# A change to a kernel

A Trainium2 kernel in raw Bass. Each change is traced through the code before it is run; then its result is given, and at the end why.

## The inputs

From the reference program:

~~~python
D_MODEL = 1024
BATCH = 1
SEQ = 256
DEPTH = 1
DEC_BATCH = 1
DEC_SEQ = 1024
PAST_LEN = 128
SSD_D_INNER = 1024
SSD_HEAD_DIM = 64
SSD_N_HEADS = SSD_D_INNER // SSD_HEAD_DIM
SSD_N_GROUPS = 2
SSD_D_STATE = 64
SSD_CONV = 5
SSD_CHUNK = 128
SSD_CONV_DIM = SSD_D_INNER + 2 * SSD_N_GROUPS * SSD_D_STATE
ATTN_HEADS = 8
ATTN_HEAD_DIM = 64
ATTN_V_DIM = 2 * ATTN_HEAD_DIM
ATTN_QK_WIDTH = ATTN_HEADS * 2 * ATTN_HEAD_DIM
ATTN_V_WIDTH = ATTN_HEADS * ATTN_V_DIM
Q_BLOCK = 128
REL_BUCKETS = 32
REL_MAX_DIST = 128
PEER_N_KEYS = 128
PEER_N_EXPERTS = PEER_N_KEYS * PEER_N_KEYS
PEER_HEADS = 8
PEER_D_KEY = 128
PEER_TOPK = 16
PEER_TOKEN_BLOCK = 128
IN_WIDTH = SSD_D_INNER + SSD_CONV_DIM + 2 * SSD_N_HEADS + 2 * ATTN_QK_WIDTH + ATTN_V_WIDTH + 2 * D_MODEL
EPS = 1e-6
kernel_name = "hybrid_ssd_diffattn_peer_encoder"
~~~

The reference program's inputs, by name, type and shape:

~~~text
x_prompt: float32 [1, 256, 1024]
x_sample: float32 [1, 1024, 1024]
rel_bias: float32 [32, 8]
norm1_gain: float32 [1, 1024]
w_in: float32 [1, 1024, 7456]
conv_w: float32 [1, 5, 1, 1280]
conv_b: float32 [1, 1280]
dt_bias_f: float32 [1, 16]
dt_bias_b: float32 [1, 16]
a_log_f: float32 [1, 16]
a_log_b: float32 [1, 16]
d_skip: float32 [1, 16]
ssd_norm_gain: float32 [1, 1024]
w_ssd_proj: float32 [1, 1024, 1024]
q_norm_gain: float32 [1, 64]
k_norm_gain: float32 [1, 64]
lambda_q1: float32 [1, 64]
lambda_k1: float32 [1, 64]
lambda_q2: float32 [1, 64]
lambda_k2: float32 [1, 64]
subln_gain: float32 [1, 128]
w_attn_proj: float32 [1, 1024, 1024]
w_out: float32 [1, 1024, 1024]
norm2_gain: float32 [1, 1024]
peer_w_q: float32 [1, 1024, 1024]
peer_sub_keys: float32 [1, 2, 128, 64]
peer_u: float32 [1, 16384, 1024]
peer_v: float32 [1, 16384, 1024]
~~~

## The kernel

This version passes the check below. Parts that the changes do not touch are left out, as marked.

~~~python
import math
from contextlib import ExitStack
import concourse.bass as bass
from concourse import mybir
F32 = mybir.dt.float32
U32 = mybir.dt.uint32
ALU = mybir.AluOpType
ACT = mybir.ActivationFunctionType
AX = mybir.AxisListType
P = 128
D = 1024
DC = D // P
PROMPT, SAMPLE = 256, 1024
T = PROMPT + SAMPLE
TB = T // P
SEQS = ((0, PROMPT), (PROMPT, SAMPLE))
SPANS = ((0, 512), (512, 512), (1024, 256))
EPS = 1e-6
# ... lines 19 to 21 left out
CONV_TILES = 10
ROW_Z, ROW_XBC, ROW_Q, ROW_K, ROW_GS, ROW_GA = 0, 1024, 2304, 3328, 4352, 5376
# ... lines 24 to 29 stand in the diff
        self.eng, self.sem, self.n = eng, sem, base
    def step(self, ins):
        ins.then_inc(self.sem, 1)
        self.n += 1
# ... lines 34 to 38 left out
class Consts:
# ... lines 40 to 44 left out
    def software_semaphore(self, name):
        return self.nc.alloc_semaphore(name=name)
# ... lines 47 to 68 left out
def project(nc, c, x, gain1, w_feat, w_v, w_dt, feat, v_tok, dt_tok):
    with ExitStack() as ctx:
        sb = lambda n, s, d=F32: ctx.enter_context(nc.sbuf_tensor(n, s, d))
        sem = c.semaphore
        FR = mybir.dt.float32r
        PASSES = ((0, 0), (0, 1), (1, 0))
        x_in = [sb(f"x_in{b}", [P, D]) for b in range(2)]
# ... lines 76 to 78 left out
        ms, rt = sb("ms", [P, 2]), sb("rt", [P, 2])
        xt = [sb(f"xt{q}", [P, 4, P]) for q in range(2)]
        xn = [sb(f"xn{j}", [P, DC, T], FR) for j in range(2)]
# ... lines 82 to 87 left out
        turned = [ctx.enter_context(nc.psum_tensor(f"turned{b}", [P, 4, P], F32)) for b in range(2)]
        acc = [ctx.enter_context(nc.psum_tensor(f"proj_acc{b}", [P, 3, 512], F32)) for b in range(2)]
        g1_in = sem("p_g1_in")
        x_loaded = [sem(f"p_x_loaded{b}") for b in range(2)]
        sq_done, rt_done, rc_done = sem("p_sq_done"), sem("p_rt_done"), sem("p_rc_done")
        ms_done, x_scaled, x_turned = sem("p_ms_done"), sem("p_x_scaled"), sem("p_x_turned")
        xt_done, x_hi, x_lo = sem("p_xt_done"), sem("p_x_hi"), sem("p_x_lo")
        raw_in = [sem(f"p_raw_in{b}") for b in range(2)]
        w_hi, w_lo = sem("p_w_hi"), sem("p_w_lo")
# ... lines 97 to 99 left out
        stored = [c.software_semaphore(f"p_stored{b}") for b in range(2)]
        HALF = PROJ_TILES // 2
        accf = [a.rearrange("p a b -> p (a b)") for a in acc]
# ... lines 103 to 309 left out
def ssd(nc, c, feat, dt_tok, conv_w, conv_b, vec32, d_col, gain, yn_feat):
    QUADS, C4 = 4, 4 * SSD_HD
    EB = 4
# ... lines 313 to 316 left out
    for t0, n in SEQS:
        lo, hi = t0 // P, (t0 + n) // P
        steps += [(lo + j, hi - 1 - j) for j in range(hi - lo - 1)]
    NS = len(steps)
    EARLY = (2, 5)
    with ExitStack() as ctx:
        sb = lambda n, s, d=F32: ctx.enter_context(nc.sbuf_tensor(n, s, d))
        ps = lambda n, s: ctx.enter_context(nc.psum_tensor(n, s, F32))
        sem = c.semaphore
        upto, since = sb("upto", [P, P]), sb("since", [P, P])
        after, before = sb("after", [P, P]), sb("before", [P, P])
# ... lines 328 to 347 left out
        x_tok = sb("x_tok", [P, TB, C4])
# ... lines 349 to 358 left out
        py = [ps(f"py{b}", [P, 512]) for b in range(2)]
# ... lines 360 to 365 left out
        x_in, z_in = sem("s_x_in"), sem("s_z_in")
        quad_done, conv_done, silu_done = sem("s_quad_done"), sem("s_conv_done"), sem("s_silu_done")
        x_turned, x_tok_done = sem("s_x_turned"), sem("s_x_tok_done")
# ... lines 369 to 375 left out
        sq_done, sum_done, root_done = sem("s_sq_done"), sem("s_sum_done"), sem("s_root_done")
# ... lines 377 to 755 left out
def attention(nc, c, feat, v_tok, rel_bias, bucket_hot, q_gain, k_gain, lam_vecs, sub_gain, o_feat):
# ... lines 757 to 761 left out
    for t0, n in SEQS:
# ... lines 763 to 776 left out
    EB = 3
    with ExitStack() as ctx:
        sb = lambda n, s, d=F32: ctx.enter_context(nc.sbuf_tensor(n, s, d))
        ps = lambda n, s: ctx.enter_context(nc.psum_tensor(n, s, F32))
        sem = c.semaphore
# ... lines 782 to 789 left out
        FR = mybir.dt.float32r
        pick = sb("pick", [P, 16, P])
# ... lines 792 to 830 left out
        with nc.Block() as block:
# ... lines 832 to 1032 left out
            def _(dve):
# ... lines 1034 to 1053 left out
                def normalise(h):
                    by_block = lambda t: t.rearrange("p (n q) -> p n q", q=P)
                    dve.wait_ge(k_in, 32 * (h + 1))
                    for m in range(2):
                        dve.wait_ge(sc_done[m], NB * h)
                    for r in range(6):
                        t0, tn = SPANS[r % 3]
                        dve.wait_ge(spread, 6 * h + r + 1)
                        if r < 3:
                            parts = [(slice(64 * m, 64 * m + 64), by_block(nq[m][64 * m:64 * m + 64, t0:t0 + tn])[:, :, ::-1])
                                     for m in range(2)]
                        else:
                            parts = [(slice(0, P), by_block(nk[:, t0:t0 + tn]))]
                        for rows, dst in parts:
                            ins = nc.vector.scalar_tensor_tensor(
                                out=dst, in0=by_block(raw[r // 3][rows, t0:t0 + tn]), scalar=(qg, kg)[r // 3][rows, 0:1],
                                in1=by_block(sc[rows, r % 4, 0:tn]), op0=ALU.mult, op1=ALU.mult)
                        ins.then_inc(spread_read, 1)
                PER = 3 * NB
                def head(h, more):
# ... lines 1074 to 1079 left out
                    def add_bias(n):
                        b, keys, at = n % EB, blocks[n][2], blocks[n][3]
# ... lines 1082 to 1091 left out
                    def combine(n):
                        b, keys = n % EB, blocks[n][2]
# ... lines 1094 to 1111 left out
                nc.vector.tensor_scalar(root[0:HEADS, :], scf[0:HEADS, 0:T], 1.0 / (2 * HD), EPS, ALU.mult, ALU.add).then_inc(root_in, 1)
                dve.wait_ge(root_done, 2)
                nc.vector.reciprocal(rinv[0:HEADS, :], root[0:HEADS, :]).then_inc(rinv_done, 1)
                rest_of_rinv(2)
                for r in range(3 * HEADS):
                    h, (t0, tn) = r // 3, SPANS[r % 3]
                    dve.wait_ge(spread, 6 * HEADS + r + 1)
                    ins = nc.vector.scalar_tensor_tensor(out=o_all[:, h, t0:t0 + tn], in0=o_all[:, h, t0:t0 + tn],
                                                         scalar=sg_[:, 0:1], in1=sc[:, r % 4, 0:tn],
                                                         op0=ALU.mult, op1=ALU.mult)
                    ins.then_inc(spread_read, 1)
# ... lines 1123 to 1129 stand in the diff
    with ExitStack() as ctx:
        sb = lambda n, s, d=F32: ctx.enter_context(nc.sbuf_tensor(n, s, d))
        sem = c.semaphore
# ... lines 1133 to 1136 left out
        gate = [sb(f"mx_gate{b}", [P, T]) for b in range(2)]
        wo = sb("mx_wo", [P, DC, D])
        g2 = sb("g2", [P, DC])
        ms, rt = sb("mx_ms", [P, 2]), sb("mx_rt", [P, 2])
        xb = [t[:, 0:D] for t in piece]
        hn = [t[:, 0:D] for t in gate]
        sq = raw[0]
        acc = [ctx.enter_context(nc.psum_tensor(f"mx_acc{b}", [P, 3, 512], F32)) for b in range(2)]
        turned = [ctx.enter_context(nc.psum_tensor(f"mx_turned{b}", [P, 4, P], F32)) for b in range(2)]
        accf = [t.rearrange("p a b -> p (a b)") for t in acc]
# ... lines 1147 to 1151 left out
        src_hi, src_lo, w_hi, w_lo, src_used = (sem(f"m_{n}") for n in ("src_hi", "src_lo", "w_hi", "w_lo", "src_used"))
        tile_done, sig_done, gated = sem("m_tile_done"), sem("m_sig_done"), sem("m_gated")
        x_in = [c.software_semaphore(f"m_x_in{b}") for b in range(2)]
        mixed_done, h_sum, h_done = sem("m_mixed_done"), sem("m_h_sum"), sem("m_h_done")
# ... lines 1156 to 1161 stand in the diff
                def load_piece(k):
                    if k >= 2:
# ... lines 1164 to 1166 left out
                def load_w(n):
                    if n >= 2:
                        sp.wait_ge(w_lo, n - 1)
                    sp.dma_start(raw[n % 2][:], (w_ssd, w_attn)[n // DC][n % DC].rearrange("p c n -> p (c n)")).then_inc(raw_in[n % 2], 16)
                def load_gate(n):
# ... lines 1172 to 1175 left out
                    row = (ROW_GS, ROW_GA)[n // DC] + n % DC * P
                    sp.dma_start(gate[n % 2][:], feat[row:row + P, :]).then_inc(gate_in[n % 2], 16)
# ... lines 1178 to 1185 left out
                sp.dma_start(g2[:], gain2).then_inc(g2_in, 16)
                load_piece(DC)
                load_piece(DC + 1)
                for n in range(2, NT):
                    load_w(n)
                    load_gate(n)
                    if n == 3:
                        sp.dma_start(wo[:], w_out).then_inc(wo_in, 16)
# ... lines 1194 to 1205 stand in the diff
                    pool.wait_ge(src_hi, k + 1)
                    nc.gpsimd.tensor_tensor(src[1][:, k % DC, :], piece[k % 2][:], src[0][:, k % DC, :].bitcast(F32),
                                            ALU.subtract).then_inc(src_lo, 1)
                def part_lo(n):
                    pool.wait_ge(w_hi, n + 1)
                    b = n % 2
                    nc.gpsimd.tensor_tensor(whole(w[b][1]), raw[b][:], whole(w[b][0]).bitcast(F32), ALU.subtract).then_inc(w_lo, 1)
# ... lines 1213 to 1220 left out
                for b in range(2):
                    pool.wait_ge(src_lo, NT)
                    pool.dma_start(xb[b], x[b * P:(b + 1) * P, :]).then_inc(x_in[b], 16)
                with pool.Fori(1, TB // 2) as i:
                    for b in range(2):
                        pool.wait_ge(h_stored[b], 16 * i)
                        pool.wait_ge(hn_done, 2 * i + b - 1)
                        pool.dma_start(xb[b], x[bass.ds((2 * i + b) * P, P), :]).then_inc(x_in[b], 16)
# ... lines 1229 to 1261 left out
            def _(pe):
# ... lines 1263 to 1287 left out
                def turn(n):
                    b = n % 2
                    pe.wait_ge(hn_done, n + 1)
                    for q in range(2):
# ... lines 1292 to 1294 left out
                        last.then_inc(hn_turned, 1)
                for n in range(TB):
                    b = n % 2
                    if n >= 2:
                        pe.wait_ge(h_done, n - 1)
# ... lines 1300 to 1303 left out
                    last.then_inc(h_sum, 1)
# ... lines 1305 to 1308 left out
            def _(dve):
                for n in range(NT):
# ... lines 1311 to 1313 left out
                    if n < DC:
                        nc.vector.tensor_tensor(mixed[:, n, :], accf[n % 2][:, 0:T], g, ALU.mult).then_inc(gated, 1)
                    else:
                        nc.vector.tensor_tensor(g, accf[n % 2][:, 0:T], g, ALU.mult).then_inc(gated, 1)
# ... lines 1318 to 1342 stand in the diff
    CANDS = SPLIT + (TOPK - WIDE) * NARROW
    with ExitStack() as ctx:
        sb = lambda n, s, d=F32: ctx.enter_context(nc.sbuf_tensor(n, s, d))
        ps = lambda n, s: ctx.enter_context(nc.psum_tensor(n, s, F32))
        sem = c.semaphore
# ... lines 1348 to 1362 left out
        pick = [sb(f"r_pick{j}", [P, SLOTS]) for j in range(2)]
        gate = sb("r_gate", [P, PHEADS, TOPK])
        gsum = sb("r_gsum", [P, PHEADS])
# ... lines 1366 to 1375 left out
        shift_done, exp_done, turned, kept, stored = (sem(f"r_{n}") for n in ("shift_done", "exp_done", "turned", "kept", "stored"))
        with nc.Block() as block:
# ... lines 1378 to 1425 left out
            def _(pe):
# ... lines 1427 to 1443 left out
                def turn(n):
# ... lines 1445 to 1449 left out
                    last.then_inc(turned, 1)
# ... lines 1451 to 1462 left out
            def _(dve):
                dve.wait_ge(rank_done, 1)
                PER = 12
                def finish(n):
                    dve.wait_ge(exp_done, n + 1)
                    nc.vector.tensor_reduce(gsum[:], gate[:], AX.X, ALU.add).then_inc(dve_f, 1)
# ... lines 1469 to 1474 stand in the diff
                    links, beats = [0], [0]
                    def beat():
                        beats[0] += 1
                        return nc.vector.memset(pace[:, beats[0] - 1:beats[0]], 0.0)
                    def step(ins):
                        ins.then_inc(dve_q, 1)
                        links[0] += 1
# ... lines 1482 to 1507 left out
                    top16(16, top, topi, psc, cut, lambda: finish(n - 1) if more else None, lambda: beat().then_inc(sc_read, 1))
                    for a0, an, at, bn in ((0, WIDE, 0, TOPK), (WIDE, TOPK - WIDE, SPLIT, NARROW)):
                        nc.vector.tensor_tensor(cand[:, :, at:at + an * bn].rearrange("p h (a b) -> p h a b", a=an),
                                                top[:, 0:8, a0:a0 + an].unsqueeze(3).broadcast_to([P, PHEADS, an, bn]),
                                                top[:, 8:16, 0:bn].unsqueeze(2).broadcast_to([P, PHEADS, an, bn]), ALU.add)
# ... lines 1513 to 1518 stand in the diff
                    settle()
                    posr = pos.rearrange("p h s -> p (h s)")
                    for j, (by, op) in enumerate(((4, ALU.logical_shift_right), (2, ALU.logical_shift_right),
# ... lines 1522 to 1525 left out
                    dve.wait_ge(turned, n)
# ... lines 1527 to 1533 left out
                    nc.vector.tensor_tensor(posf[1][:], posf[1][:], posi[2][:], ALU.add).then_inc(pos_done, 1)
                    dve.wait_ge(pos_done, n + 1)
                    for j in (1, 0):
                        nc.vector.tensor_tensor(hit[j][:], rank[:].unsqueeze(1).broadcast_to([P, SLOTS, TOPK]),
# ... lines 1538 to 1544 stand in the diff
    GRP = 4
    RING = 4
    ROUNDS = P // (GRP * RING)
# ... lines 1548 to 1555 stand in the diff
        second = [sb(f"g_second{b}", [P, GRP, KEYS]) for b in range(RING)]
        out = [sb(f"g_out{b}", [P, KEYS, P]) for b in range(2)]
        acc = [ctx.enter_context(nc.psum_tensor(f"g_acc{b}", [P, GRP, KEYS], F32)) for b in range(RING)]
        r_in, key_done = sem("g_r_in"), sem("g_key_done")
        marked = [sem(f"g_marked{b}") for b in range(RING)]
        neg_done, distance_done, act_marked = sem("g_neg_done"), sem("g_distance_done"), sem("g_act_marked")
        scaled = [sem(f"g_scaled{b}") for b in range(RING)]
        summed = [sem(f"g_summed{b}") for b in range(RING)]
        kept = [sem(f"g_kept{b}") for b in range(RING)]
        stored = [sem(f"g_stored{b}") for b in range(2)]
        with nc.Block() as block:
            @block.gpsimd
            def _(pool):
# ... lines 1569 to 1575 stand in the diff
                        nc.gpsimd.tensor_tensor(second[p][:], second[p][:],
                                                r[:, 2, bass.ds(t, GRP)].unsqueeze(2).broadcast_to([P, GRP, KEYS]),
# ... lines 1578 to 1598 stand in the diff
                        for row, ones in ((1, second), (0, first))[:1 if p == RING - 1 else 2]:
                            ins = nc.vector.tensor_tensor(ones[p][:], key[:].unsqueeze(1).broadcast_to([P, GRP, KEYS]),
                                                          r[:, row, bass.ds(t, GRP)].unsqueeze(2).broadcast_to([P, GRP, KEYS]), ALU.is_equal)
# ... lines 1602 to 1608 stand in the diff
                            pe.wait_ge(scaled[p], n + 1)
                            if p == RING - 1:
# ... lines 1611 to 1617 left out
            def _(act):
                def keep(p, n, b, j):
                    act.wait_ge(summed[p], n + 1)
                    dst = out[b][:, :, bass.ds((j * RING + p) * GRP, GRP)].rearrange("a b t -> a t b")
                    nc.scalar.activation(dst, acc[p][:], ACT.Copy).then_inc(kept[p], 1)
# ... lines 1623 to 1629 left out
                    nc.scalar.activation(act_first[h][:], act_first[h][:], ACT.Relu, scale=-1.0, bias=1.0).then_inc(act_marked, 1)
                act.wait_ge(neg_done, 1)
# ... lines 1632 to 1638 stand in the diff
                            for h in range(2):
                                n = (2 * i + b) * ROUNDS + 2 * j + h
                                act.wait_ge(summed[RING - 1], n)
                                distances(n + 1, 1 - h)
                                for p in range(RING):
# ... lines 1644 to 1678 stand in the diff
                sp.dma_start(u_raw[:], u_exp[0]).then_inc(u_in, 16)
# ... lines 1680 to 1706 stand in the diff
                    act.wait_ge(u_in, 16 * (k + 1))
                    nc.scalar.activation(whole(u[b][0]), u_raw[:], ACT.Copy).then_inc(u_hi, 1)
                def split_v(k, b):
# ... lines 1710 to 1727 stand in the diff
                split_u(0, 0)
                for k in range(DC):
                    act.wait_ge(x_in[k % 2], 16 * (k // 2 + 1))
# ... lines 1731 to 1737 stand in the diff
            @block.gpsimd
            def _(pool):
                def rest_u(k, b):
                    pool.wait_ge(u_hi, k + 1)
                    nc.gpsimd.tensor_tensor(whole(u[b][1]), u_raw[:], whole(u[b][0]).bitcast(F32), ALU.subtract).then_inc(u_lo, 1)
# ... lines 1743 to 1760 stand in the diff
                            jobs += [(blk, half) for half in range(2)]
                    terms = [] if last_step else [(kk, p, q) for kk in range(DC) for p, q in ((0, 0), (0, 1), (1, 0))]
                    if terms:
# ... lines 1764 to 1772 stand in the diff
                    slots = max(len(jobs), 1)
                    for n in range(slots):
                        upto = (n + 1) * len(terms) // slots
                        for i in range(done, upto):
# ... lines 1777 to 1781 left out
                            if i == len(terms) - 1:
                                ins.then_inc(h_done, 1)
                        done = upto
                        if jobs:
                            blk, half = jobs[n]
                            tile = 2 * blk + half
# ... lines 1788 to 1804 stand in the diff
                step(NK, 0, last_step=True)
            @block.vector
            def _(dve):
# ... lines 1808 to 1823 stand in the diff
                    for tile in range(lo, hi):
                        for s, (first_block, _) in enumerate(GROUPS):
                            if first_step and tile == 2 * first_block:
                                dve.wait_ge(h_in[s], 16)
# ... lines 1828 to 1861 stand in the diff
    feat = scratch("feat_dram", (PROJ_TILES * P, T))
# ... lines 1863 to 1870 stand in the diff
        c.end_stage()
        ssd(nc, c, feat, dt_tok, a["conv_w"], a["conv_b"], a["vec32"], a["d_col"], a["ssd_gain"], yn_feat)
        c.end_stage()
# ... lines 1874 to 1887 stand in the diff
    return w.reshape(DC, P, -1).transpose(1, 0, 2)
# ... lines 1889 to 1896 left out
def kernel(**inputs):
# ... lines 1898 to 1904 left out
    w_xbc_z, w_dt, w_q, w_k, w_v, w_gates = (w_in[:, :ends[1]], w_in[:, ends[1]:ends[2]], w_in[:, ends[2]:ends[3]],
                                             w_in[:, ends[3]:ends[4]], w_in[:, ends[4]:ends[5]], w_in[:, ends[5]:])
    by_k2 = lambda e: e.reshape(KEYS, KEYS, D).transpose(1, 0, 2)
    laid = dict(
# ... lines 1909 to 1924 left out
        w_ssd=tiles(w["w_ssd_proj"]),
# ... lines 1926 to 1931 stand in the diff
        v_exp=by_k2(w["peer_v"]),
# ... lines 1933 to 1943 left out
~~~

## The check

Each version is built for the chip and then run in the instruction-level simulator with its race detector on. The run must end, and the outputs must be finite and agree with the reference within bounds. A version can fail by a data race, a semaphore race, a deadlock, NaN or inf, wrong values, a read of memory that it has not written, or a refusal by the build. The simulator fills memory that was never written with NaN and refuses most reads of bytes that still belong to an earlier tile.

## Change 1, to the kernel above

~~~diff
--- before.py
+++ after.py
@@ -24,6 +24,9 @@
 PROJ_TILES = 50
 KEYS, TOPK, PHEADS = 128, 16, 8
 REL, REL_MAX = 32, 128
+GB = PROMPT // P
+TD = T - PROMPT
+DB = TD // P
 LAM_INIT = 0.8 - 0.6 * math.exp(-0.3 * 0)
 class Chain:
     def __init__(self, eng, sem, base=0):
@@ -1123,7 +1126,7 @@
                     if r % 3 == 2:
                         dve.wait_ge(spread_read, 6 * HEADS + r + 1)
                         dve.nop().then_inc(out_done, 1)
-def mix(nc, c, x, feat, yn_feat, o_feat, w_ssd, w_attn, w_out, gain2, h_tok, mixed):
+def mix(nc, c, x, feat, yn_feat, o_feat, w_ssd, w_attn, w_out, gain2, h_tok, hn_tok, mixed):
     FR = mybir.dt.float32r
     PASSES = ((0, 0), (0, 1), (1, 0))
     NT = 2 * DC
@@ -1156,6 +1159,7 @@
         sq_done, ms_done, rt_done, rc_done = sem("m_sq_done"), sem("m_ms_done"), sem("m_rt_done"), sem("m_rc_done")
         hn_done, hn_turned, xn2_done = sem("m_hn_done"), sem("m_hn_turned"), sem("m_xn2_done")
         h_stored = [sem(f"m_h_stored{b}") for b in range(2)]
+        hn_stored = [sem(f"m_hn_stored{b}") for b in range(2)]
         with nc.Block() as block:
             @block.sync
             def _(sp):
@@ -1194,12 +1198,18 @@
                     if n == DC:
                         for k in range(DC + 2, NT):
                             load_piece(k)
-                with sp.Fori(0, TB // 2) as i:
+                for n in range(GB):
+                    sp.wait_ge(h_done, n + 1)
+                    sp.dma_start(h_tok[n * P:(n + 1) * P, :], xb[n]).then_inc(h_stored[n], 16)
+                    sp.wait_ge(hn_done, n + 1)
+                    sp.dma_start(hn_tok[n * P:(n + 1) * P, :], hn[n]).then_inc(hn_stored[n], 16)
+                with sp.Fori(1, TB // 2) as i:
                     for b in range(2):
                         sp.wait_ge(h_done, 2 * i + b + 1)
                         sp.dma_start(h_tok[bass.ds((2 * i + b) * P, P), :], xb[b]).then_inc(h_stored[b], 16)
                 for b in range(2):
                     sp.wait_ge(h_stored[b], 16 * (TB // 2))
+                    sp.wait_ge(hn_stored[b], 16)
             @block.gpsimd
             def _(pool):
                 def piece_lo(k):
@@ -1318,25 +1328,31 @@
                         dve.wait_ge(gated, n + 1)
                         nc.vector.tensor_tensor(mixed[:, n - DC, :], mixed[:, n - DC, :], g, ALU.add).then_inc(mixed_done, 1)
                 dve.wait_ge(g2_in, 16)
-                with dve.Fori(0, TB // 2) as i:
+                def normalise(i, b):
+                    n = 2 * i + b
+                    dve.wait_ge(h_sum, n + 1)
+                    dve.wait_ge(x_in[b], 16 * (i + 1))
+                    nc.vector.tensor_tensor(xb[b], accf[b][:, 0:D], xb[b], ALU.add).then_inc(h_done, 1)
+                    dve.wait_ge(sq_done, n + 1)
+                    nc.vector.tensor_scalar(rt[:, b:b + 1], ms[:, b:b + 1], 1.0 / D, EPS, ALU.mult, ALU.add).then_inc(ms_done, 1)
+                    dve.wait_ge(rt_done, n + 1)
+                    nc.vector.reciprocal(ms[:, b:b + 1], rt[:, b:b + 1]).then_inc(rc_done, 1)
+                    dve.wait_ge(rc_done, n + 1)
+                    dve.wait_ge(hn_turned, 4 * i)
+                    nc.vector.tensor_scalar(hn[b], xb[b], ms[:, b:b + 1], None, ALU.mult).then_inc(hn_done, 1)
+                    for q in range(2):
+                        dve.wait_ge(hn_turned, 2 * n + q + 1)
+                        nc.vector.tensor_tensor(mixed[:, 4 * q:4 * q + 4, bass.ds(n * P, P)], turned[q][:],
+                                                g2[:, 4 * q:4 * q + 4].unsqueeze(2).broadcast_to([P, 4, P]),
+                                                ALU.mult).then_inc(xn2_done, 1)
+                for b in range(2):
+                    normalise(0, b)
+                for b in range(2):
+                    dve.wait_ge(hn_stored[b], 16)
+                with dve.Fori(1, TB // 2) as i:
                     for b in range(2):
-                        n = 2 * i + b
-                        dve.wait_ge(h_sum, n + 1)
-                        dve.wait_ge(x_in[b], 16 * (i + 1))
-                        nc.vector.tensor_tensor(xb[b], accf[b][:, 0:D], xb[b], ALU.add).then_inc(h_done, 1)
-                        dve.wait_ge(sq_done, n + 1)
-                        nc.vector.tensor_scalar(rt[:, b:b + 1], ms[:, b:b + 1], 1.0 / D, EPS, ALU.mult, ALU.add).then_inc(ms_done, 1)
-                        dve.wait_ge(rt_done, n + 1)
-                        nc.vector.reciprocal(ms[:, b:b + 1], rt[:, b:b + 1]).then_inc(rc_done, 1)
-                        dve.wait_ge(rc_done, n + 1)
-                        dve.wait_ge(hn_turned, 4 * i)
-                        nc.vector.tensor_scalar(hn[b], xb[b], ms[:, b:b + 1], None, ALU.mult).then_inc(hn_done, 1)
-                        for q in range(2):
-                            dve.wait_ge(hn_turned, 2 * n + q + 1)
-                            nc.vector.tensor_tensor(mixed[:, 4 * q:4 * q + 4, bass.ds(n * P, P)], turned[q][:],
-                                                    g2[:, 4 * q:4 * q + 4].unsqueeze(2).broadcast_to([P, 4, P]),
-                                                    ALU.mult).then_inc(xn2_done, 1)
-def route(nc, c, xn, w_q, keys, routed, xn2_feat):
+                        normalise(i, b)
+def route(nc, c, xn, w_q, keys, routed, xn2_feat, expert_tok, gate_tok):
     SLOTS, WIDE, NARROW = PHEADS * TOPK, 4, 4
     assert (WIDE + 1) * (NARROW + 1) > TOPK
     SPLIT = WIDE * TOPK
@@ -1469,6 +1485,9 @@
                     dve.wait_ge(dve_f, 2 * n + 1)
                     nc.vector.reciprocal(gsum[:], gsum[:]).then_inc(dve_f, 1)
                     dve.wait_ge(dve_f, 2 * n + 2)
+                    if isinstance(n, int) and n < GB:
+                        nc.vector.tensor_tensor(gate_tok[:, n, :].rearrange("p (h s) -> p h s", h=PHEADS), gate[:],
+                                                gsum[:].unsqueeze(2).broadcast_to([P, PHEADS, TOPK]), ALU.mult)
                     nc.vector.tensor_tensor(gate[:], gate[:], gsum[:].unsqueeze(2).broadcast_to([P, PHEADS, TOPK]),
                                             ALU.mult).then_inc(gate_done, 1)
                 def block_of(n, more):
@@ -1513,6 +1532,9 @@
                     dve.wait_ge(dve_q, n * PER + links[0])
                     for j in range(2):
                         dve.wait_ge(pick_done[j], n)
+                    if isinstance(n, int) and 1 <= n <= GB:
+                        nc.vector.scalar_tensor_tensor(out=expert_tok[:, n - 1, :], in0=pick[1][:], scalar=float(KEYS), in1=pick[0][:],
+                                                       op0=ALU.mult, op1=ALU.add)
                     step(nc.vector.tensor_copy(topf[:], topi[:]))
                     settle()
                     top16(PHEADS, best, pos, cand, ccut, lambda: None, lambda: None)
@@ -1538,7 +1560,9 @@
                                                 posf[j][:].unsqueeze(2).broadcast_to([P, SLOTS, TOPK]), ALU.is_equal).then_inc(marked[j], 1)
                     assert links[0] == PER, links
                 block_of(0, False)
-                with dve.Fori(1, TB) as n:
+                for n in range(1, GB + 1):
+                    block_of(n, True)
+                with dve.Fori(GB + 1, TB) as n:
                     block_of(n, True)
                 finish(TB - 1)
 def spread_gates(nc, c, routed, gates):
@@ -1548,8 +1572,8 @@
     with ExitStack() as ctx:
         sb = lambda n, s, d=F32: ctx.enter_context(nc.sbuf_tensor(n, s, d))
         sem = c.semaphore
-        r = sb("g_routed", [P, 3, T])
-        neg_first = sb("g_neg_first", [P, T + GRP * RING])
+        r = sb("g_routed", [P, 3, TD])
+        neg_first = sb("g_neg_first", [P, TD + GRP * RING])
         act_first = [sb(f"g_act_first{b}", [P, GRP, KEYS]) for b in range(2)]
         key = sb("g_key", [P, KEYS])
         first = [sb(f"g_first{b}", [P, GRP, KEYS]) for b in range(RING - 1)]
@@ -1569,7 +1593,7 @@
                 pool.iota(key[:], pattern=[[1, KEYS]], base=0, channel_multiplier=0,
                           allow_small_or_imprecise_dtypes=True).then_inc(key_done, 1)
                 pool.wait_ge(key_done, 1)
-                with pool.Fori(0, TB * ROUNDS) as i:
+                with pool.Fori(0, DB * ROUNDS) as i:
                     for p in range(RING):
                         t = (i * RING + p) * GRP
                         pool.wait_ge(marked[p], i + 1)
@@ -1578,21 +1602,21 @@
                                                 ALU.mult).then_inc(scaled[p], 1)
             @block.sync
             def _(sp):
-                sp.dma_start(r[:], routed).then_inc(r_in, 16)
-                with sp.Fori(0, TB // 2) as i:
+                sp.dma_start(r[:], routed[:, :, PROMPT:]).then_inc(r_in, 16)
+                with sp.Fori(0, DB // 2) as i:
                     for b in range(2):
                         for p in range(RING):
                             sp.wait_ge(kept[p], (2 * i + b + 1) * ROUNDS)
                         sp.dma_start(gates[:, :, bass.ds((2 * i + b) * P, P)].rearrange("b a t -> a b t"), out[b][:]).then_inc(stored[b], 16)
                 for b in range(2):
-                    sp.wait_ge(stored[b], 16 * (TB // 2))
+                    sp.wait_ge(stored[b], 16 * (DB // 2))
             @block.vector
             def _(dve):
                 dve.wait_ge(r_in, 16)
                 dve.wait_ge(key_done, 1)
-                nc.vector.memset(neg_first[:, T:], 0.0)
-                nc.vector.tensor_scalar(neg_first[:, 0:T], r[:, 0, :], -1.0, None, ALU.mult).then_inc(neg_done, 1)
-                with dve.Fori(0, TB * ROUNDS) as i:
+                nc.vector.memset(neg_first[:, TD:], 0.0)
+                nc.vector.tensor_scalar(neg_first[:, 0:TD], r[:, 0, :], -1.0, None, ALU.mult).then_inc(neg_done, 1)
+                with dve.Fori(0, DB * ROUNDS) as i:
                     for p in range(RING):
                         t = (i * RING + p) * GRP
                         dve.wait_ge(summed[p], i)
@@ -1602,7 +1626,7 @@
                         ins.then_inc(marked[p], 1)
             @block.tensor
             def _(pe):
-                with pe.Fori(0, TB * ROUNDS // 2) as i:
+                with pe.Fori(0, DB * ROUNDS // 2) as i:
                     for h in range(2):
                         n = 2 * i + h
                         for p in range(RING):
@@ -1632,7 +1656,7 @@
                 act.wait_ge(key_done, 1)
                 distances(0, 0)
                 mark(0, 0)
-                with act.Fori(0, TB // 2) as i:
+                with act.Fori(0, DB // 2) as i:
                     for b in range(2):
                         act.wait_ge(stored[b], 16 * i)
                         with act.Fori(0, ROUNDS // 2) as j:
@@ -1644,35 +1668,49 @@
                                     keep(p, n, b, 2 * j + h)
                                     if p == 0:
                                         mark(n + 1, 1 - h)
-def experts(nc, c, xn2_feat, h_tok, gates, u_exp, v_exp, y):
+def experts(nc, c, xn2_feat, h_tok, hn_tok, gates, gain2_row, expert_tok, gate_tok, u_exp, v_exp, u_rows, y):
     FR = mybir.dt.float32r
     NK = KEYS
-    GROUPS = ((0, 4), (4, 4), (8, 2))
-    ORING = 5
+    HALVES = ((0, 512), (512, 512))
+    GROUPS = ((0, 4), (4, 4))
+    NS = len(HALVES)
+    ORING = 6
+    OT = 2 * DB
+    RB = 4
+    UROWS = GB * KEYS
+    US = UROWS // RB
     with ExitStack() as ctx:
         sb = lambda n, s, d=F32: ctx.enter_context(nc.sbuf_tensor(n, s, d))
         sem = c.semaphore
-        xs = [sb(f"e_x{j}", [P, DC, T], FR) for j in range(2)]
-        acc = sb("e_acc", [P, TB, D])
+        xs = [sb(f"e_x{j}", [P, DC, TD], FR) for j in range(2)]
+        acc = sb("e_acc", [P, DB, D])
         u_raw, v_raw = sb("e_u_raw", [P, DC * P]), sb("e_v_raw", [P, D])
         u = [[sb(f"e_u{b}{j}", [P, DC, P], FR) for j in range(2)] for b in range(2)]
         v = [[sb(f"e_v{b}{j}", [P, D], FR) for j in range(2)] for b in range(2)]
-        g = [sb(f"e_g{b}", [P, T]) for b in range(2)]
-        act_h = sb("e_act", [P, T])
-        w = [sb(f"e_w{j}", [P, T], FR) for j in range(2)]
-        ph = [ctx.enter_context(nc.psum_tensor(f"e_ph{s}", [P, 512], F32)) for s in range(3)]
+        g = [sb(f"e_g{b}", [P, TD]) for b in range(2)]
+        act_h = sb("e_act", [P, TD])
+        w = [sb(f"e_w{j}", [P, TD], FR) for j in range(2)]
+        row = [sb(f"e_row{j}", [P, D]) for j in range(RB)]
+        x_tok, acc_tok = sb("e_x_tok", [P, GB, D]), sb("e_acc_tok", [P, GB, D])
+        dots = [sb(f"e_dots{b}", [P, RB]) for b in range(2)]
+        h_slot, w_slot = sb("e_h_slot", [P, UROWS]), sb("e_w_slot", [P, UROWS])
+        ph = [ctx.enter_context(nc.psum_tensor(f"e_ph{s}", [P, 512], F32)) for s in range(NS)]
         po = [ctx.enter_context(nc.psum_tensor(f"e_po{s}", [P, 512], F32)) for s in range(ORING)]
         x_in = [sem(f"e_x_in{b}") for b in range(2)]
         x_hi, x_lo = sem("e_x_hi"), sem("e_x_lo")
-        h_in = [sem(f"e_h_in{s}") for s in range(3)]
+        h_in = [sem(f"e_h_in{s}") for s in range(NS)]
         u_in, v_in = sem("e_u_in"), sem("e_v_in")
         g_in = [sem(f"e_g_in{b}") for b in range(2)]
         u_hi, u_lo, v_hi, v_lo = sem("e_u_hi"), sem("e_u_lo"), sem("e_v_hi"), sem("e_v_lo")
         h_done, gelu_done = sem("e_h_done"), sem("e_gelu_done")
         wt_done, w_hi, w_lo = sem("e_wt_done"), sem("e_w_hi"), sem("e_w_lo")
         o_done, o_added, y_out = sem("e_o_done"), sem("e_o_added"), sem("e_y_out")
+        tok_in, gain_in, x_tok_done = sem("e_tok_in"), sem("e_gain_in"), sem("e_x_tok_done")
+        row_in = [c.software_semaphore(f"e_row_in{j}") for j in range(RB)]
+        row_used, dots_kept = sem("e_row_used"), sem("e_dots_kept")
+        slot_gelu, slot_weighted = sem("e_slot_gelu"), sem("e_slot_weighted")
         whole = lambda t: t.rearrange("p a b -> p (a b)")
-        OT = 2 * TB
+        v_rows = v_exp.rearrange("a b d -> (a b) d")
         with nc.Block() as block:
             @block.sync
             def _(sp):
@@ -1680,27 +1718,33 @@
                 for k in range(DC):
                     if k >= 2:
                         sp.wait_ge(x_lo, k - 1)
-                    sp.dma_start(g[k % 2][:], xn2_feat[k * P:(k + 1) * P, :]).then_inc(x_in[k % 2], 16)
+                    sp.dma_start(g[k % 2][:], xn2_feat[k * P:(k + 1) * P, PROMPT:]).then_inc(x_in[k % 2], 16)
+                sp.dma_start(x_tok[:], hn_tok.rearrange("(c p) n -> p c n", p=P)).then_inc(tok_in, 16)
+                sp.dma_start(row[0][:], gain2_row.broadcast_to([P, D])).then_inc(gain_in, 16)
                 sp.wait_ge(x_lo, DC)
                 sp.dma_start(g[0][:], gates[0]).then_inc(g_in[0], 16)
                 sp.dma_start(v_raw[:], v_exp[0]).then_inc(v_in, 16)
                 def ahead(k, b):
                     sp.wait_ge(u_lo, k + 1)
                     sp.dma_start(u_raw[:], u_exp[bass.ds(k + 1, 1)].rearrange("a p n -> (a p) n")).then_inc(u_in, 16)
-                    sp.wait_ge(wt_done, 3 * k)
+                    sp.wait_ge(wt_done, NS * k)
                     sp.dma_start(g[1 - b][:], gates[bass.ds(k + 1, 1)].rearrange("a p n -> (a p) n")).then_inc(g_in[1 - b], 16)
                     sp.wait_ge(v_lo, k + 1)
                     sp.dma_start(v_raw[:], v_exp[bass.ds(k + 1, 1)].rearrange("a p n -> (a p) n")).then_inc(v_in, 16)
                 ahead(0, 0)
                 for s, (lo, n) in enumerate(GROUPS):
-                    sp.dma_start(acc[:, lo:lo + n, :], h_tok[lo * P:(lo + n) * P, :].rearrange("(c p) n -> p c n", p=P)).then_inc(h_in[s], 16)
+                    sp.dma_start(acc[:, lo:lo + n, :], h_tok[PROMPT + lo * P:PROMPT + (lo + n) * P, :].rearrange("(c p) n -> p c n", p=P)).then_inc(h_in[s], 16)
+                sp.wait_ge(tok_in, 16)
+                sp.dma_start(acc_tok[:], h_tok[0:PROMPT, :].rearrange("(c p) n -> p c n", p=P)).then_inc(tok_in, 16)
                 with sp.Fori(0, NK // 2 - 1) as i:
                     for b in range(2):
                         ahead(2 * i + 1 + b, 1 - b)
-                for n in range(TB):
+                for n in range(DB):
                     sp.wait_ge(o_added, (NK - 1) * OT + 2 * n + 2)
-                    sp.dma_start(y[n * P:(n + 1) * P, :], acc[:, n, :]).then_inc(y_out, 16)
-                sp.wait_ge(y_out, 16 * TB)
+                    sp.dma_start(y[PROMPT + n * P:PROMPT + (n + 1) * P, :], acc[:, n, :]).then_inc(y_out, 16)
+                sp.wait_ge(row_used, 2 * UROWS)
+                sp.dma_start(y[0:PROMPT, :].rearrange("(c p) n -> p c n", p=P), acc_tok[:]).then_inc(y_out, 16)
+                sp.wait_ge(y_out, 16 * (DB + 1))
             @block.scalar
             def _(act):
                 def split_u(k, b):
@@ -1710,18 +1754,18 @@
                     act.wait_ge(v_in, 16 * (k + 1))
                     nc.scalar.activation(v[b][0][:], v_raw[:], ACT.Copy).then_inc(v_hi, 1)
                 def step(k, b, more, first=False):
-                    for s, (t0, tn) in enumerate(SPANS):
-                        act.wait_ge(h_done, 3 * k + s + 1)
+                    for s, (t0, tn) in enumerate(HALVES):
+                        act.wait_ge(h_done, NS * k + s + 1)
                         if not first:
-                            act.wait_ge(w_lo, 3 * (k - 1) + s + 1)
+                            act.wait_ge(w_lo, NS * (k - 1) + s + 1)
                         nc.scalar.activation(act_h[:, t0:t0 + tn], ph[s][:, 0:tn], ACT.Gelu).then_inc(gelu_done, 1)
                         if s == 0 and more:
-                            act.wait_ge(h_done, 3 * k)
+                            act.wait_ge(h_done, NS * k)
                             split_u(k + 1, 1 - b)
-                        if s == 2 and more:
+                        if s == NS - 1 and more:
                             act.wait_ge(o_done, k * OT)
                             split_v(k + 1, 1 - b)
-                        act.wait_ge(wt_done, 3 * k + s + 1)
+                        act.wait_ge(wt_done, NS * k + s + 1)
                         if not first:
                             act.wait_ge(o_done, (k - 1) * OT + 2 * sum(GROUPS[s]))
                         nc.scalar.activation(w[0][:, t0:t0 + tn], act_h[:, t0:t0 + tn], ACT.Copy).then_inc(w_hi, 1)
@@ -1731,7 +1775,12 @@
                     nc.scalar.activation(xs[0][:, k, :], g[k % 2][:], ACT.Copy).then_inc(x_hi, 1)
                 split_v(0, 0)
                 step(0, 0, True, first=True)
-                with act.Fori(0, NK // 2 - 1) as i:
+                with act.Fori(0, US // 2) as i:
+                    for b in range(2):
+                        step(2 * i + 1 + b, 1 - b, True)
+                act.wait_ge(dots_kept, US)
+                nc.scalar.activation(h_slot[:], h_slot[:], ACT.Gelu).then_inc(slot_gelu, 1)
+                with act.Fori(US // 2, NK // 2 - 1) as i:
                     for b in range(2):
                         step(2 * i + 1 + b, 1 - b, True)
                 step(NK - 1, 1, False)
@@ -1743,18 +1792,28 @@
                 def rest_v(k, b):
                     pool.wait_ge(v_hi, k + 1)
                     nc.gpsimd.tensor_tensor(v[b][1][:], v_raw[:], v[b][0][:].bitcast(F32), ALU.subtract).then_inc(v_lo, 1)
+                def fetch(i):
+                    slot, n = i % UROWS // GB, i % GB
+                    if i >= RB:
+                        pool.wait_ge(row_used, i - RB + 1)
+                    pool.indirect_dma_start(out=row[i % RB][:], out_offset=None, in_=u_rows if i < UROWS else v_rows,
+                                            in_offset=bass.IndirectOffsetOnAxis(ap=expert_tok[:, n, slot:slot + 1], axis=0)).then_inc(row_in[i % RB], 16)
                 rest_u(0, 0)
+                pool.wait_ge(x_tok_done, GB)
+                for i in range(RB):
+                    fetch(i)
                 rest_v(0, 0)
-                with pool.Fori(0, NK // 2 - 1) as i:
-                    for b in range(2):
-                        rest_u(2 * i + 1 + b, 1 - b)
-                        rest_v(2 * i + 1 + b, 1 - b)
-                rest_u(NK - 1, 1)
-                rest_v(NK - 1, 1)
+                for k in range(1, NK):
+                    rest_u(k, k % 2)
+                    for m in range(2):
+                        fetch(RB * k + m)
+                    rest_v(k, k % 2)
+                    for m in range(2, RB):
+                        fetch(RB * k + m)
             @block.tensor
             def _(pe):
                 def products(k, b, s, first, last_step):
-                    t0, tn = SPANS[s]
+                    t0, tn = HALVES[s]
                     jobs = []
                     if not first:
                         for blk in range(GROUPS[s][0], GROUPS[s][0] + GROUPS[s][1]):
@@ -1764,9 +1823,9 @@
                         if s == 0:
                             pe.wait_ge(u_lo, k + 1)
                         if not first:
-                            pe.wait_ge(gelu_done, 3 * (k - 1) + s + 1)
+                            pe.wait_ge(gelu_done, NS * (k - 1) + s + 1)
                     if jobs:
-                        pe.wait_ge(w_lo, 3 * (k - 1) + s + 1)
+                        pe.wait_ge(w_lo, NS * (k - 1) + s + 1)
                         if s == 0:
                             pe.wait_ge(v_lo, k)
                     done = 0
@@ -1788,17 +1847,20 @@
                             out = po[tile % ORING]
                             if tile >= ORING:
                                 pe.wait_ge(o_added, (k - 1) * OT + tile - ORING + 1)
-                            else:
-                                pe.wait_ge(o_added, (k - 1) * OT)
+                            elif not isinstance(k, int) or k >= 2:
+                                held = tile + (OT - 1 - tile) // ORING * ORING
+                                pe.wait_ge(o_added, (k - 2) * OT + held + 1)
                             for i, (p, q) in enumerate(((0, 0), (0, 1), (1, 0))):
                                 ins = nc.tensor.matmul(out[:], w[p][:, blk * P:(blk + 1) * P], v[1 - b][q][:, half * 512:(half + 1) * 512],
                                                        start=(i == 0), stop=(i == 2))
                             ins.then_inc(o_done, 1)
                 def step(k, b, first=False, last_step=False):
-                    for s in range(3):
+                    for s in range(NS):
                         products(k, b, s, first, last_step)
                 step(0, 0, first=True)
-                with pe.Fori(0, NK // 2 - 1) as i:
+                for k in (1, 2):
+                    step(k, k % 2)
+                with pe.Fori(1, NK // 2 - 1) as i:
                     for b in range(2):
                         step(2 * i + 1 + b, 1 - b)
                 step(NK - 1, 1)
@@ -1808,16 +1870,20 @@
                 for k in range(DC):
                     dve.wait_ge(x_hi, k + 1)
                     nc.vector.tensor_tensor(xs[1][:, k, :], g[k % 2][:], xs[0][:, k, :].bitcast(F32), ALU.subtract).then_inc(x_lo, 1)
+                dve.wait_ge(tok_in, 16)
+                dve.wait_ge(gain_in, 16)
+                for n in range(GB):
+                    nc.vector.tensor_tensor(x_tok[:, n, :], x_tok[:, n, :], row[0][:], ALU.mult).then_inc(x_tok_done, 1)
                 def weights(k, b, s, loads=None):
-                    t0, tn = SPANS[s]
+                    t0, tn = HALVES[s]
                     a = act_h[:, t0:t0 + tn]
                     if loads is not None:
                         dve.wait_ge(g_in[b], 16 * loads)
-                    dve.wait_ge(gelu_done, 3 * k + s + 1)
+                    dve.wait_ge(gelu_done, NS * k + s + 1)
                     nc.vector.tensor_tensor(a, a, g[b][:, t0:t0 + tn], ALU.mult).then_inc(wt_done, 1)
                 def rest(k, s):
-                    t0, tn = SPANS[s]
-                    dve.wait_ge(w_hi, 3 * k + s + 1)
+                    t0, tn = HALVES[s]
+                    dve.wait_ge(w_hi, NS * k + s + 1)
                     nc.vector.tensor_tensor(w[1][:, t0:t0 + tn], act_h[:, t0:t0 + tn], w[0][:, t0:t0 + tn].bitcast(F32),
                                             ALU.subtract).then_inc(w_lo, 1)
                 def add_outputs(k, lo, hi, first_step=False):
@@ -1828,34 +1894,63 @@
                         a = acc[:, tile // 2, tile % 2 * 512:(tile % 2 + 1) * 512]
                         dve.wait_ge(o_done, k * OT + tile + 1)
                         nc.vector.tensor_tensor(a, a, po[tile % ORING][:], ALU.add).then_inc(o_added, 1)
-                def step(k, b, loads, last_step=False, second=False):
+                def dot(k, m, b):
+                    dve.wait_ge(row_in[m], 16 * k)
+                    nc.vector.scalar_tensor_tensor(out=row[m][:], in0=row[m][:], scalar=1.0, in1=x_tok[:, m % GB, :],
+                                                   op0=ALU.mult, op1=ALU.mult, accum_out=dots[b][:, m:m + 1]).then_inc(row_used, 1)
+                def keep_dots(k, b):
+                    dve.wait_ge(row_used, RB * k)
+                    nc.vector.tensor_copy(h_slot[:, bass.ds((k - 1) * RB, RB)], dots[b][:]).then_inc(dots_kept, 1)
+                def blend(k, m):
+                    dve.wait_ge(row_in[m], 16 * k)
+                    dve.wait_ge(row_used, RB * (k - 1) + m - GB + 1)
+                    nc.vector.scalar_tensor_tensor(out=acc_tok[:, m % GB, :], in0=row[m][:],
+                                                   scalar=w_slot[:, bass.ds((k - 1 - US) * RB + m, 1)], in1=acc_tok[:, m % GB, :],
+                                                   op0=ALU.mult, op1=ALU.add).then_inc(row_used, 1)
+                def step(k, b, loads, last_step=False, second=False, blending=False):
+                    def row_work(m):
+                        if blending:
+                            blend(k, m)
+                        else:
+                            dot(k, m, b)
                     add_outputs(k - 1, 0, 2, second)
-                    weights(k - 1, 1 - b, 2)
-                    add_outputs(k - 1, 2, 8, second)
-                    rest(k - 1, 2)
-                    add_outputs(k - 1, 8, 10, second)
+                    weights(k - 1, 1 - b, 1)
+                    add_outputs(k - 1, 2, 4, second)
+                    row_work(0)
+                    add_outputs(k - 1, 4, 5, second)
+                    rest(k - 1, 1)
+                    add_outputs(k - 1, 5, 7, second)
+                    row_work(1)
+                    add_outputs(k - 1, 7, 10, second)
                     if not last_step:
                         weights(k, b, 0, loads)
-                    add_outputs(k - 1, 10, 16, second)
+                    add_outputs(k - 1, 10, 12, second)
+                    row_work(2)
+                    add_outputs(k - 1, 12, 13, second)
                     if not last_step:
                         rest(k, 0)
-                    add_outputs(k - 1, 16, 18, second)
-                    if not last_step:
-                        weights(k, b, 1)
-                    add_outputs(k - 1, 18, 20, second)
-                    if not last_step:
-                        rest(k, 1)
+                    add_outputs(k - 1, 13, 15, second)
+                    row_work(3)
+                    add_outputs(k - 1, 15, 16, second)
+                    if not blending:
+                        keep_dots(k, b)
                 weights(0, 0, 0, 1)
                 rest(0, 0)
-                weights(0, 0, 1)
-                rest(0, 1)
                 for k in (1, 2):
                     step(k, k % 2, k // 2 + 1, second=(k == 1))
-                with dve.Fori(1, NK // 2 - 1) as i:
+                with dve.Fori(1, US // 2) as i:
                     for b in range(2):
                         step(2 * i + 1 + b, 1 - b, i + 1 + b)
-                step(NK - 1, 1, NK // 2)
-                step(NK, 0, None, last_step=True)
+                dve.wait_ge(slot_gelu, 1)
+                dve.wait_ge(tok_in, 32)
+                nc.vector.tensor_tensor(w_slot.rearrange("p (s n) -> p n s", n=GB), h_slot.rearrange("p (s n) -> p n s", n=GB), gate_tok[:],
+                                        ALU.mult).then_inc(slot_weighted, 1)
+                dve.wait_ge(slot_weighted, 1)
+                with dve.Fori(US // 2, NK // 2 - 1) as i:
+                    for b in range(2):
+                        step(2 * i + 1 + b, 1 - b, i + 1 + b, blending=True)
+                step(NK - 1, 1, NK // 2, blending=True)
+                step(NK, 0, None, last_step=True, blending=True)
 def encoder_block(nc, a, y):
     def scratch(name, shape):
         return nc.dram_tensor(name, shape, F32, kind="Internal").ap()
@@ -1863,8 +1958,9 @@
     v_tok, dt_tok = scratch("v_tok_dram", (T, D)), scratch("dt_tok_dram", (T, 2 * SSD_HEADS))
     yn_feat, o_feat = scratch("yn_feat_dram", (D, T)), scratch("o_feat_dram", (D, T))
     h_tok, xn2_feat = scratch("h_tok_dram", (T, D)), scratch("xn2_feat_dram", (D, T))
+    hn_tok = scratch("hn_tok_dram", (PROMPT, D))
     routed = scratch("routed_dram", (P, 3, T))
-    gates = scratch("gates_dram", (KEYS, KEYS, T))
+    gates = scratch("gates_dram", (KEYS, KEYS, TD))
     with ExitStack() as ctx:
         c = constants(nc, ctx)
         project(nc, c, a["x"], a["gain1"], a["w_feat"], a["w_v"], a["w_dt"], feat, v_tok, dt_tok)
@@ -1874,14 +1970,16 @@
         attention(nc, c, feat, v_tok, a["rel_bias"], a["bucket_hot"], a["q_gain"], a["k_gain"], a["lam_vecs"],
                   a["sub_gain"], o_feat)
         c.end_stage()
+        expert_tok = ctx.enter_context(nc.sbuf_tensor("expert_tok", [P, GB, KEYS], U32))
+        gate_tok = ctx.enter_context(nc.sbuf_tensor("gate_tok", [P, GB, KEYS], F32))
         with nc.sbuf_tensor("xn2", [P, DC, T], F32) as xn2:
-            mix(nc, c, a["x"], feat, yn_feat, o_feat, a["w_ssd"], a["w_attn"], a["w_out"], a["gain2"], h_tok, xn2)
+            mix(nc, c, a["x"], feat, yn_feat, o_feat, a["w_ssd"], a["w_attn"], a["w_out"], a["gain2"], h_tok, hn_tok, xn2)
             c.end_stage()
-            route(nc, c, xn2, a["w_q"], a["keys"], routed, xn2_feat)
+            route(nc, c, xn2, a["w_q"], a["keys"], routed, xn2_feat, expert_tok, gate_tok)
             c.end_stage()
         spread_gates(nc, c, routed, gates)
         c.end_stage()
-        experts(nc, c, xn2_feat, h_tok, gates, a["u_exp"], a["v_exp"], y)
+        experts(nc, c, xn2_feat, h_tok, hn_tok, gates, a["gain2_row"], expert_tok, gate_tok, a["u_exp"], a["v_exp"], a["u_rows"], y)
 def tiles(w):
     return w.reshape(DC, P, -1, P).transpose(2, 1, 0, 3)
 def rows(w):
@@ -1926,6 +2024,8 @@
         w_attn=tiles(w["w_attn_proj"]),
         w_out=rows(w["w_out"]),
         gain2=column(w["norm2_gain"]),
+        gain2_row=w["norm2_gain"].reshape(1, D),
+        u_rows=by_k2(w["peer_u"]).reshape(KEYS * KEYS, D),
         w_q=rows(w["peer_w_q"]),
         keys=w["peer_sub_keys"].transpose(0, 2, 1).reshape(P, KEYS),
         u_exp=by_k2(w["peer_u"]).reshape(KEYS, KEYS, DC, P).transpose(0, 3, 2, 1).reshape(KEYS, P, DC * KEYS),
~~~

### Trace

1. The diff, in order.
- Constants: `GB = 2`, `TD = 1024`, `DB = 8`.
- `mix`: new `hn_tok` and `hn_stored[0..1]`. The first two blocks leave the SP and vector loops as unrolled trips, and `hn[b]` is also stored.
- `route`: new `gate_tok` and `expert_tok` (U32). Blocks 1 and 2 are unrolled.
- `spread_gates`: `r`, `neg_first`, the loops and `gates` shrink to 1024 tokens.
- `experts`: two halves replace three spans. PSUM holds two `ph` and six `po` banks. New are the `row` ring of 4, `x_tok`, `acc_tok`, `dots`, `h_slot`, `w_slot` and their semaphores. SP, ACT, Pool, PE and vector streams all change.
- `encoder_block` and the input layout: the new scratch, the two tiles, `gain2_row` and `u_rows`.

2. `mix`: can `hn[b]` be overwritten while its store reads it? SP stores `hn[n]` after `hn_done` n+1. The vector stream waits `hn_stored[b]` 16 for both b before trip i=1. For n=0 and 1, SP waits `h_done` 1, `hn_done` 1, `h_done` 2, `hn_done` 2, all raised by `normalise(0, 0)` and `normalise(0, 1)` before that wait, so no circle forms. Pool reloads `xb[b]` at i=1 after `h_stored[b]` 16 and `hn_done` b+1. `h_stored` ends at 16 + 4·16 = 80 = 16·5. Closed.

3. `route`: do the two new tiles get the right blocks? `finish(n - 1)` inside `block_of(1)` and `block_of(2)` gets integers 0 and 1, so `gate_tok[:, 0]` and `[:, 1]` are written before `gate` is rescaled. `expert_tok[:, n - 1]` is written at n=1 and 2, after `pick_done[j]` reaches n. Its value is pick[1]·128 + pick[0], which matches `by_k2`, where the second key is the outer index. The lines that write `pick` are left out. `end_stage` stands between these writes and the reads in `experts`.

4. `spread_gates`: ROUNDS = 128/16 = 8, so Pool and vector run 64 trips and PE 32 double trips. Stores reach 16·4 per slot. `neg_first` keeps its 16 zero columns past TD. The counts agree.

5. `experts`, space. In bytes per partition: `xs` 65536, `acc` 32768, raw 8192, `u` and `v` 32768, `g` 8192, `act_h` 4096, `w` 8192, `row` 16384, `x_tok` and `acc_tok` 16384, `dots` 32, slots 2048; 194592 in all. With the two outer tiles it is 196640, and the constants are left out. The Trainium skill's SBUF page gives about 208 KiB usable, so 16 KiB remain. PSUM is 2 + 6 = 8 banks of 2 KiB, which exactly fills a partition.

6. PE's new wait on `po`. For tile 0, `held` = 12; for tile 4, `held` = 10; for tile 5, 11. Each is the last tile of the previous step in that slot of six, and (k−2)·16 + held + 1 counts its addition. Tile 6 and above wait on tile−6 of the same step. At k=1 the banks are fresh. Closed.

7. Row ring. `row[0]` first holds the gain. Pool waits `x_tok_done` 2 before `fetch(0)`, so the gain has been read. Fetch i goes to `row[i % 4]` after `row_used` i−3. `dot(k, m, b)` waits `row_in[m]` 16·k, the k-th fill of that slot. Rows 0–255 serve k=1..64 and rows 256–511 serve k=65..128. `acc_tok` is ordered by `tok_in` 32, which SP raises only after seeing 16.

8. Can Pool's fetches stall its `rest_v`? In Pool's k trip, `fetch(4k+1)` needs `row_used` 4k−2, raised by `row_work(1)` of vector step k. That needs tiles 0–6 of PE step k, with `v_lo` k, already raised by the earlier `rest_v(k−1)`. PE step k also needs `u_lo` k+1, from `rest_u(k)`, which precedes those fetches. No circle there.

9. Can the one-time Gelu over `h_slot` meet its partner? ACT runs `act.Fori(0, US // 2)` with US = 256/4 = 64, so k = 2i+1+b covers 1..64. Only then come `act.wait_ge(dots_kept, US)` and the activation that raises `slot_gelu`. The vector stream runs k=1, 2, then `Fori(1, 32)`, k=3..64, and then `dve.wait_ge(slot_gelu, 1)`. The tails of the two streams at k=64 decide.

10. Counting `wt_done`. The prologue `weights(0, 0, 0, 1)` makes it 1. Vector step k runs `weights(k - 1, 1 - b, 1)` and `weights(k, b, 0, loads)`, two increments. After step 1 it is 3, after step 2 it is 5, after step 32 it is 65, after step 64 it is 129. The second half of trip 64, `weights(64, ·, 1)`, belongs to vector step 65, which stands behind the `slot_gelu` wait.

11. ACT's step 64. At s=0 it waits `wt_done` 2·64+0+1 = 129, which vector step 64 supplies. At s=1 it runs Gelu and `split_v(65)`, then `act.wait_ge(wt_done, NS * k + s + 1)`, which is 2·64+1+1 = 130. That wait has no condition on `more` or `first`. So ACT cannot leave step 64 until the 130th `weights`, while the vector engine cannot issue it before ACT's activation on `h_slot`, which follows step 64.

12. Could something else supply the missing increment? `wt_done` is raised only in `weights`, by the vector engine, and the stream is in program order; the Trainium skill's tensor-engine page describes VectorE and ScalarE as strict FIFO. `slot_gelu` is raised only by that one ACT instruction. Each engine therefore holds what the other needs, whatever the timing. The other engines then stop too: PE step 65's s=1 outputs need `w_lo` 130, which comes from `rest(64, 1)`, also in vector step 65.

13. Remaining places. `dots[b]` is copied after `row_used` 4k and reused two steps later. The y store waits `row_used` 512 = 2·256, which agrees with 128 steps of 4. `y_out` ends at 16·9. No earlier fault appears in these.

14. Weighing: the circle between ACT at `wt_done` 130 and the vector engine at `slot_gelu` 1 holds on every schedule, at the turn from dots to blends. No race or refusal was found before it; constants and some `route` lines are unseen. The forecast is a run that stops half-way through `experts` with these two engines waiting on each other.

Verdict before the run: it deadlocks (chance of passing: 4 in 100).

### Result

The version deadlocked.

~~~text
DeadlockException: Deadlock detected!
simulate(): machine quiescent with 17 timeline(s) still parked — deadlock:
  Core 0: DVE waits for ACT, ACT waits for DVE.
  The program has branches, so an instruction said to be still to come may never run.
  Core 0: DVE is stuck at I-14046 (EventSemaphore, just before kernel.py:1946): e_slot_gelu (Sem137) is 0 and must be >= 1. ACT I-10223 (Activation, kernel.py:1782) would add 1, but comes 4 instructions after I-10217, where ACT is stuck.
  Core 0: ACT is stuck at I-10217 (RegisterAlu, just before kernel.py:1771): e_wt_done (Sem120) is 129 and must be >= 130. DVE I-14071 (TensorTensor, kernel.py:1883) would add 1, but comes 9 instructions after I-14046, where DVE is stuck; 6 more instructions would add to it.
  Core 0: PE is stuck at I-13258 (Matmult, kernel.py:1854): e_o_added (Sem12
~~~

## Trying a fix

Step 11 found it: the stuck ACT wait is `e_wt_done` 129 of 130, the stuck DVE wait `e_slot_gelu` 0 of 1; the PE line is cut. A repair must place the `h_slot` Gelu before ACT's 130 wait, where only vector step 64 is needed.

~~~diff
--- before.py
+++ after.py
@@ -1766,4 +1766,7 @@
                             act.wait_ge(o_done, k * OT)
                             split_v(k + 1, 1 - b)
+                        if s == NS - 1 and isinstance(k, int) and k == US:
+                            act.wait_ge(dots_kept, US)
+                            nc.scalar.activation(h_slot[:], h_slot[:], ACT.Gelu).then_inc(slot_gelu, 1)
                         act.wait_ge(wt_done, NS * k + s + 1)
                         if not first:
@@ -1776,9 +1779,9 @@
                 split_v(0, 0)
                 step(0, 0, True, first=True)
-                with act.Fori(0, US // 2) as i:
+                with act.Fori(0, US // 2 - 1) as i:
                     for b in range(2):
                         step(2 * i + 1 + b, 1 - b, True)
-                act.wait_ge(dots_kept, US)
-                nc.scalar.activation(h_slot[:], h_slot[:], ACT.Gelu).then_inc(slot_gelu, 1)
+                for k in (US - 1, US):
+                    step(k, k % 2, True)
                 with act.Fori(US // 2, NK // 2 - 1) as i:
                     for b in range(2):
~~~

ACT's loop now covers steps 1 to 62, and 63 and 64 are unrolled with the same buffers. Before the moved Gelu, ACT needs `h_done` 130, `o_done` 1024 and `dots_kept` 64, all reachable by the end of vector step 64. The vector engine then passes `slot_gelu` and supplies `wt_done` 130. No space or semaphore total changes. The blend half has never run, so a wrong value or a race there is the remaining risk. Chance of passing: 86 in 100.

The patched version passed the check.

The pass confirms that the Gelu in ACT's step 64 breaks the circle and that the blend half runs to correct outputs; nothing was run on a chip. It is a cure; ACT's last copy of step 64 waits in any case for `wt_done` 130, which stands after `dots_kept` 64 in the vector stream. "A repair must place" is too strong: by the code, the vector engine could instead take its `slot_gelu` wait in step 65, between `weights(64, ·, 1)` and the first `blend`.

## Why change 1 failed

In-order streams with crossed waits stop on every schedule. A chip would hang too, since VectorE and ScalarE queues are strict FIFO by the Trainium skill's PSUM page. Before the change, `weights` for a step's last span also stood in the next vector step, but no wait on later ACT work stood in front of it.

The trace in hindsight. Steps 10 and 11 decided it: 129 supplied, 130 asked, and both values stand in the message. One point in step 12 is off: it gives `w_lo` 130 as what stops PE, but the message shows PE at an output matmul waiting on `e_o_added`. That fits tile 6 in the s=0 half of step 65, which needs `o_added` 64·16+1 where vector step 64 left 64·16, so PE never reaches the `w_lo` 130 wait. The circle between ACT and the vector engine is unaffected.

The failing run also shows that the build and the earlier stages let it get that far, including the space sum of step 5, which rested on left-out constants, and the left-out `pick` lines of step 3 as far as hanging goes. The values in `expert_tok` and `gate_tok` are settled only by the patched version, which keeps those lines and passes.

To carry over. When a software-pipelined loop is split to insert a one-time handshake between two engines, count at the split what each stream's last trip still needs from the other stream's next trip, and check that the new wait does not stand in front of it.
